# A change to a kernel

A Trainium2 kernel in Tile. Each change is traced through the code before it is run; then its result is given, and at the end why.

## The inputs

From the reference program:

~~~python
D_MODEL = 1024
BATCH = 1
SEQ = 512
DEPTH = 2
HEAD_DIM = 64
H_FOX = 8
H_SB = 8
N_HEADS = H_FOX + H_SB
MIX_WIDTH = N_HEADS * HEAD_DIM
ATTN_IN = 3 * MIX_WIDTH + H_FOX
CONV_WIDTH = D_MODEL
CONV_K = 3
FFN_CONV_K = 3
D_FF = 2816
Q_BLOCK = 128
N_ATTN = (DEPTH + 1) // 2
N_CONV = DEPTH // 2
EPS = 1e-6
kernel_name = 'fox_stickbreak_shortconv_hybrid'
_drawn_inputs = setup_inputs
def setup_inputs(seed: int = 0) -> dict:
    key = jax.random.key(seed)
    ks = jax.random.split(key, 20)
    f32 = jnp.float32
    out_scale = (2 * DEPTH) ** -0.5
    def normal(k, shape, scale):
        return scale * jax.random.normal(k, shape, f32)
    def gain(k, shape):
        return 1.0 + 0.05 * jax.random.normal(k, shape, f32)
    x = jax.random.normal(ks[0], (BATCH, SEQ, D_MODEL), f32)
    attn_norm = gain(ks[1], (N_ATTN, D_MODEL))
    attn_w_in = normal(ks[2], (N_ATTN, D_MODEL, ATTN_IN), D_MODEL ** -0.5)
    attn_f_bias = jnp.linspace(1.0, 6.0, H_FOX, dtype=f32)[None, :] + normal(ks[3], (N_ATTN, H_FOX), 0.1)
    fox_q_gain = gain(ks[4], (N_ATTN, HEAD_DIM))
    fox_k_gain = gain(ks[5], (N_ATTN, HEAD_DIM))
    sb_q_gain = gain(ks[6], (N_ATTN, HEAD_DIM))
    sb_k_gain = gain(ks[7], (N_ATTN, HEAD_DIM))
    attn_w_out = normal(ks[8], (N_ATTN, MIX_WIDTH, D_MODEL), out_scale * MIX_WIDTH ** -0.5)
    conv_norm = gain(ks[9], (N_CONV, D_MODEL))
    conv_w_in = normal(ks[10], (N_CONV, D_MODEL, 3 * CONV_WIDTH), D_MODEL ** -0.5)
    conv_kernel = normal(ks[11], (N_CONV, CONV_K, CONV_WIDTH), CONV_K ** -0.5)
    conv_w_out = normal(ks[12], (N_CONV, CONV_WIDTH, D_MODEL), out_scale * CONV_WIDTH ** -0.5)
    ffn_norm = gain(ks[13], (DEPTH, D_MODEL))
    ffn_w_up = normal(ks[14], (DEPTH, D_MODEL, 2 * D_FF), D_MODEL ** -0.5)
    ffn_conv = normal(ks[15], (DEPTH, FFN_CONV_K, 2 * D_FF), FFN_CONV_K ** -0.5)
    ffn_w_down = normal(ks[16], (DEPTH, D_FF, D_MODEL), out_scale * D_FF ** -0.5)
    return {
        'x': x,
        'attn_norm': attn_norm, 'attn_w_in': attn_w_in, 'attn_f_bias': attn_f_bias,
        'fox_q_gain': fox_q_gain, 'fox_k_gain': fox_k_gain,
        'sb_q_gain': sb_q_gain, 'sb_k_gain': sb_k_gain, 'attn_w_out': attn_w_out,
        'conv_norm': conv_norm, 'conv_w_in': conv_w_in, 'conv_kernel': conv_kernel,
        'conv_w_out': conv_w_out,
        'ffn_norm': ffn_norm, 'ffn_w_up': ffn_w_up, 'ffn_conv': ffn_conv, 'ffn_w_down': ffn_w_down,
    }
def setup_inputs(seed=0):
    import zlib
    import numpy as np
    out = dict(_drawn_inputs(seed))
    spreads = {}
    factors = {'attn_norm': 2.715,
     'fox_q_gain': 8.0,
     'fox_k_gain': 8.0,
     'sb_q_gain': 7.914,
     'sb_k_gain': 8.0,
     'ffn_norm': 2.938,
     'conv_norm': 3.864}
    for name, (base, spread) in spreads.items():
        noise = np.random.default_rng([zlib.crc32(name.encode()), seed]).standard_normal(out[name].shape)
        drawn = base * np.exp(spread * noise) if base else spread * noise
        out[name] = __import__('jax').numpy.asarray(drawn.astype(out[name].dtype))
    for name, factor in factors.items():
        out[name] = (out[name] * factor).astype(out[name].dtype)
    return out
~~~

## The kernel

This version passes the check below. Parts that the changes do not touch are left out, as marked.

~~~python
from contextlib import ExitStack
import concourse.bass as bass
import concourse.tile as tile
from concourse import mybir
from concourse._compat import with_exitstack
from concourse.masks import make_identity
F32 = mybir.dt.float32
F32R = mybir.dt.float32r
BF16 = mybir.dt.bfloat16
I32 = mybir.dt.int32
AF = mybir.ActivationFunctionType
ALU = mybir.AluOpType
AX = mybir.AxisListType
P = 128
S = 512
NB = S // P
D = 1024
ND = D // P
DFF = 2816
NF = DFF // P
HD = 64
EPS = 1e-6
MASKED = -1.0e30
CHUNK = 1056
# ... lines 25 to 31 stand in the diff
        self.turn, self.since = turn, 0.0
class Op:
    def __init__(self, engine, us, fn, rank, mode):
        self.engine, self.us, self.fn, self.rank, self.mode = engine, us, fn, rank, mode
        self.deps, self.slots, self.start, self.done = [], [], None, None
# ... lines 37 to 43 stand in the diff
        self.rings[name] = (size, [], strict)
    def op(self, engine, us, fn, r=(), w=(), rank=0.0, mode=None, ahead=()):
        o = Op(engine, us, fn, rank, mode or ("full" if engine == "PE" else None))
        o.ahead, o.index = list(ahead), len(self.ops)
        seen = set()
        for key in r:
            seen.update(self.wrote.get(key, ()))
        for key in w:
            seen.update(self.wrote.get(key, ()))
            seen.update(self.read.get(key, ()))
        for key in r:
            self.read.setdefault(key, []).append(o)
        for key in w:
            self.wrote[key], self.read[key] = [o], []
        o.deps = [d for d in self.ops if d in seen] if len(seen) > 8 else list(seen)
        for key in (*r, *w):
            slot = key if isinstance(key, Slot) else key[0] if isinstance(key, tuple) and isinstance(key[0], Slot) else None
            if slot is not None and slot not in o.slots:
                o.slots.append(slot)
                slot.ops.append(o)
        self.ops.append(o)
        return o
    def lands(self, o, on):
# ... lines 67 to 79 stand in the diff
    def order(self):
        left = {o: len(o.deps) for o in self.ops}
        users = {}
        for o in self.ops:
            for d in o.deps:
                users.setdefault(d, []).append(o)
        waiting = {}
        for o in self.ops:
            if not left[o]:
                waiting.setdefault(o.engine, []).append(o)
        free, mode, stream, table, out = {}, [None], [0.0], "sigmoid", []
        self.at = {}
        while any(waiting.values()):
            best = None
            for engine, ops in waiting.items():
# ... lines 95 to 106 stand in the diff
                        found.append((t, o))
# ... lines 108 to 117 stand in the diff
            t, o = best
            engine, us = o.engine, o.us
            if engine == "PE":
                if mode[0] not in (None, o.mode):
                    us += self.SWITCH
                mode[0] = o.mode
            if engine == "ACT" and o.mode not in (None, table):
                us += self.TABLE
                table = o.mode
            o.start = t
            free[engine] = t + us
            o.done = t + us + self.AFTER[engine]
            if engine == "SP":
                stream[0] = max(stream[0], t + 2.8) + us * 1.1
                free[engine] = t + 0.5
                o.done = stream[0] + 0.1
            for slot in (*o.slots, *o.ahead):
                if slot.number is None:
                    slot.since = self.room(slot)
                    slot.number = len(self.rings[slot.ring][1])
                    self.rings[slot.ring][1].append(slot)
            self.chunk = max(self.chunk, getattr(o, "chunk", 0))
            waiting[engine].remove(o)
            out.append(o)
            for u in users.get(o, ()):
                left[u] -= 1
                if not left[u]:
                    waiting.setdefault(u.engine, []).append(u)
        assert len(out) == len(self.ops), "operations left"
        return out
    def issue(self):
        for o in self.order():
            for slot in (*o.slots, *o.ahead):
                if slot.tile is None:
                    slot.tile = slot.make()
            o.fn()
@with_exitstack
def trunk(
    ctx: ExitStack,
    tc: tile.TileContext,
    x, attn_norm, attn_w_in, attn_f_bias, fox_q_gain, fox_k_gain, sb_q_gain, sb_k_gain,
    attn_w_out, conv_norm, conv_w_in, conv_kernel, conv_w_out, ffn_norm, ffn_w_up,
    ffn_conv, ffn_w_down, out,
):
    nc = tc.nc
    act, dve, pe, pool = nc.scalar, nc.vector, nc.tensor, nc.gpsimd
    const = ctx.enter_context(tc.tile_pool(name="const", bufs=1))
    wp = ctx.enter_context(tc.tile_pool(name="wp", bufs=3))
    work = ctx.enter_context(tc.tile_pool(name="work", bufs=2))
    tiny = ctx.enter_context(tc.tile_pool(name="tiny", bufs=4))
    n_ps, pools = [0], {}
    def bank(tag):
        n_ps[0] += 1
        ps = pools["ps"]
        return ps.tile([P, S], F32, tag=tag, name=f"ps{tag}{n_ps[0]}", bufs={"a": 2, "b": 4, "c": 2}[tag])
    def f32(ap):
        return ap.bitcast(F32)
    blank = tiny.tile([P, P], BF16, tag="blank", name="blank", bufs=1)
    nc.vector.memset(blank, 0.0)
    first = const.tile([8, P], F32, tag="first", name="first")
    act.dma_start(first, attn_norm[0].rearrange("(t p) -> t p", p=P))
    heads_in = const.tile([4, P], F32, tag="heads_in", name="heads_in")
    f_bias = const.tile([P, 8], F32, tag="f_bias", name="f_bias")
    for i, g in enumerate((fox_q_gain, fox_k_gain, sb_q_gain, sb_k_gain)):
        nc.gpsimd.dma_start(heads_in[i:i + 1, :].rearrange("o (j d) -> o j d", j=2), g[:, None, :].to_broadcast([1, 2, HD]))
    warm = tiny.tile([P, 1], F32, tag="warm", name="warm", bufs=1)
    act.activation(warm, blank[:, 0:1], AF.Sigmoid)
    ident = const.tile([P, P], F32, tag="ident", name="ident")
    make_identity(nc, ident)
    eye = const.tile([P, S], BF16, tag="eye", name="eye")
    pool.memset(eye, 0.0)
    ident16 = eye[:, S - P:S]
    make_identity(nc, ident16)
    mask = const.tile([P, P], BF16, tag="mask", name="mask")
    pool.memset(mask, 0.0)
    pool.affine_select(out=mask, in_=mask, pattern=[[-1, P]], compare_op=ALU.is_ge, fill=MASKED, base=0, channel_multiplier=1)
    head_ones = const.tile([P, 2, 32], F32, tag="head_ones", name="head_ones")
    pool.memset(head_ones, 0.0)
    for i in range(2):
        for e in range(2):
            pool.memset(head_ones[e * HD:(e + 1) * HD, i, 2 * i + e:2 * i + e + 1], 1.0)
    ones = const.tile([P, 1], F32, tag="ones", name="ones")
    pool.memset(ones, 1.0)
    gains = const.tile([P, 48], F32, tag="gains", name="gains")
    taps = const.tile([P, 4 * 66], F32, tag="taps", name="taps")
    first_gains = const.tile([P, 8], F32, tag="first_gains", name="first_gains")
    head_gains = const.tile([P, 4], F32, tag="head_gains", name="head_gains")
    def gain_of(norm, f):
        return gains[:, norm + f:norm + f + 1]
    def ffn_tap(layer, j, t):
        i = (layer * 3 + j) * 44 + t
        return taps[:, i:i + 1]
    def conv_tap(j, t):
        i = 24 + j * 8 + t
        return gains[:, i:i + 1]
    def behind(later, earlier):
        tc.add_manual_dep(
            later.ins, earlier.ins.name,
            mybir.DependencyInfo(mybir.DependencyClass.NoSync, mybir.DependencyReason.DATA), reason="order",
        )
    clock, later, fillers, quota = [0.0], [], [], [0.0]
    def spend(us):
        clock[0] += us
        while later and later[0][0] <= clock[0]:
            later.pop(0)[2]()
    def after(us, fn):
        later.append((clock[0] + us, len(later), fn))
        later.sort(key=lambda e: e[0])
    def flush():
        while later:
            later.pop(0)[2]()
    def fill(us):
        quota[0] += us
        while quota[0] > 0 and fillers:
            before = clock[0]
            if next(fillers[0], None) is None:
                fillers.pop(0)
            quota[0] -= clock[0] - before
# ... lines 236 to 238 left out
    wanted, ready, at, halve = [], [], [0], {}
    def want(dram, k0, nk, c0, n, *more):
        wanted.append((dram, k0, nk, (c0, n) + more))
    def load(i):
        dram, k0, nk, parts = wanted[i]
        n = sum(parts[1::2])
        raw = wp.tile([P, CHUNK], F32, tag="raw", name=f"raw{i}")
        hi = wp.tile([P, CHUNK], F32R, tag="whi", name=f"whi{i}", bufs=3)
        lo = wp.tile([P, CHUNK], F32R, tag="wlo", name=f"wlo{i}", bufs=3)
# ... lines 248 to 254 left out
        def part(a, b):
            at_ = slice(a * n, b * n)
            made = act.activation(hi[:, at_], raw[:, at_], AF.Copy)
            dve.tensor_tensor(lo[:, at_], raw[:, at_], f32(hi[:, at_]), op=ALU.subtract)
            return made
        halve[i] = part, nk
        return [t[:, 0:nk * n].rearrange("p (k c) -> p k c", c=n) for t in (hi, lo)]
    def split_all(i, last=None):
        part, nk = halve.pop(i)
        made = part(0, nk)
        if last is not None:
            behind(made, last)
    def weights(ahead=AHEAD):
        while len(ready) < min(len(wanted), at[0] + 1 + ahead):
            ready.append(load(len(ready)))
            split_all(len(ready) - 1)
        at[0] += 1
        return ready[at[0] - 1]
# ... lines 273 to 278 left out
    def mm3(acc, w, rhs, first, last):
        hi, lo = (turns(x) for x in rhs)
        pe.matmul(acc, w[0], hi, start=first, stop=False)
# ... lines 282 to 284 left out
    h = const.tile([P, ND, S], F32, tag="h", name="h")
    hs_hi = const.tile([P, ND, S], F32R, tag="hs_hi", name="hs_hi")
    hs_lo = const.tile([P, ND, S], F32R, tag="hs_lo", name="hs_lo")
    class Norm:
        def __init__(self, name, base, acc=True):
            self.name, self.base = name, base
            self.row, self.held = None, []
            self.acc = work.tile([P, S], F32, tag="y", name=f"nacc_{name}") if acc else None
        def feed(self, f, src):
            g = gain_of(self.base, f)
# ... lines 295 to 302 left out
        def scale_steps(self, sums):
            made = {}
            def mean():
                made["v"] = tiny.tile([P, NB], F32, tag="nv", name=f"nv_{self.name}")
                self.col = const.tile([P, NB], F32, tag="ncol", name=f"ncol_{self.name}", bufs=2)
                dve.tensor_scalar(made["v"], sums, 1.0 / D, EPS, op0=ALU.mult, op1=ALU.add)
            return [mean] + rsqrt(lambda: self.col, lambda: made["v"], NB, self.name)
        def scale(self, sums):
            for step in self.scale_steps(sums):
                step()
            after(NROWS, self.spread)
        def spread(self):
            self.row = rowp.tile([P, S], F32, tag="nrow", name=f"nrow_{self.name}")
            t = bank("c")
            for b in range(NB):
                pe.transpose(t[:, b * P:(b + 1) * P], self.col[:, b:b + 1].to_broadcast([P, P]), ident)
            act.activation(self.row, t, AF.Copy)
            for fn in self.held:
                fn()
        def scaled(self, fn):
            if self.row is None:
# ... lines 324 to 334 left out
    def rsqrt(dst, v, n, name):
        have = {}
        def t(tag, dt=F32):
            return tiny.tile([P, n], dt, tag=f"{tag}{n}", name=f"{tag}_{name}")
# ... lines 339 to 358 left out
        steps = [half, shifted, guess]
        for i in range(3):
            steps += [square, product, lambda i=i: better(i == 2)]
        return steps
# ... lines 363 to 384 left out
    for o in range(ND):
        for part in (2, 1, 0):
            want(conv_w_in[0], 0, 8, part * D + o * P, P)
# ... lines 388 to 399 left out
    def choose():
        one = const.tile([P, 4, 4], F32, tag="one", name="one")
        pool.memset(one, 0.0)
        for j in range(4):
            for e in range(2):
                pool.affine_select(
                    out=one[:, j, :], in_=one[:, j, :], pattern=[[-1, 4]], compare_op=ALU.not_equal,
                    fill=1.0, base=-(e * HD + 4 * j), channel_multiplier=1,
                )
        both = const.tile([P, 2, 4], F32, tag="both", name="both")
        pool.tensor_tensor(both, one[:, 0::2, :], one[:, 1::2, :], op=ALU.add)
        two = const.tile([P, 4, 2], F32, tag="two", name="two")
        pool.tensor_tensor(two, one[:, :, 0:2], one[:, :, 2:4], op=ALU.add)
        by = const.tile([P, 4], F32, tag="by", name="by")
        pool.tensor_tensor(by, two[:, :, 0], two[:, :, 1], op=ALU.add)
        cols = const.tile([P, 4], F32, tag="cols", name="cols")
# ... lines 416 to 418 left out
        sel = {n: cols[:, i:i + 1] for i, n in enumerate(("hi", "lo", "q", "-k"))}
# ... lines 420 to 422 left out
    gate = const.tile([P, NB, 8], F32, tag="gate", name="gate")
    def mm3_rhs(acc, lhs, w, first, last):
        pe.matmul(acc, lhs[0], w[0], start=first, stop=False)
        pe.matmul(acc, lhs[0], w[1], start=False, stop=False)
        pe.matmul(acc, lhs[1], w[0], start=False, stop=last)
    rx2 = const.tile([P, NB], F32, tag="rx2", name="rx2")
# ... lines 429 to 431 left out
    def load_small():
# ... lines 433 to 437 left out
        for layer in range(2):
            rows = ffn_conv[layer].rearrange("j (t p) -> (j t) p", p=P)
            for half in range(2):
                q.dma_start(taps_in()[:, 2 * layer + half, :], rows[66 * half:66 * (half + 1), :])
    plan = Plan()
    attn = ExitStack()
    ap_ = attn.enter_context(tc.tile_pool(name="attn", bufs=1))
    aps = attn.enter_context(tc.tile_pool(name="aps", bufs=2, space=bass.MemoryType.PSUM))
    names = [0]
    def ring(name, size, pool_, shape, dt=F32, tag=None):
        plan.ring(name, size, name not in ("acc", "turn", "y", "sq"))
# ... lines 449 to 452 left out
        def slot():
# ... lines 454 to 457 left out
    score_ = ring("score", 2, aps, [P, 2, S])
# ... lines 459 to 475 left out
    dl = ap_.tile([P, 4, S], F32R, tag="dl", name="dl")
    dr = ap_.tile([P, S], F32R, tag="dr", name="dr")
# ... lines 478 to 485 left out
    def PE(us, fn, **k):
        return plan.op("PE", us, fn, **k)
    def series(steps, r, w, rank, us=0.075):
        for i, fn in enumerate(steps):
            names[0] += 1
            key = ("series", names[0])
            DVE(us, fn, r=r, w=[key] if i < len(steps) - 1 else [key, *w], rank=rank)
            r = [key]
    CORE, FILLER, EVICT = 0.0, 10000.0, -2.0
    class Weights:
# ... lines 496 to 510 left out
        def load(self, dram, k0, per, cols, i):
# ... lines 512 to 521 left out
            at_ = slice(i * per * n, (i + 1) * per * n)
            plan.op("SP", per * n * P * 4 / 340e3, dma, w=[(self.raw, i)], rank=self.number)
            ACT(act_us(per * n), lambda: act.activation(self.hi.tile[:, at_], self.raw.tile[:, at_], AF.Copy),
                r=[(self.raw, i)], w=[(self.hi, i)], rank=self.rank)
            DVE(dve_us(per * n), lambda: dve.tensor_tensor(
                self.lo.tile[:, at_], self.raw.tile[:, at_], f32(self.hi.tile[:, at_]), op=ALU.subtract),
                r=[(self.raw, i), (self.hi, i)], w=[(self.lo, i)], rank=self.rank)
        def rank(self, plan_):
            return URGENT if self.number <= plan_.chunk + 1 else CORE + 5000.0 + self.number
# ... lines 531 to 533 left out
        def get(self, k, c=slice(None)):
            return tuple(s.tile[:, k * self.n:(k + 1) * self.n][:, c] for s in (self.hi, self.lo))
    URGENT = -1.0
    def dense(bank_, at_, w, k, x, x_keys, first, last, seq, us=0.648, ahead=()):
        def fn():
            plan_at = bank_.tile
            mm3(plan_at, tuple(t[:, at_] for t in w.get(k)), x(), first, last)
        o = PE(us, fn, r=[*w.keys(k), *x_keys], w=[bank_], rank=FILLER + seq, ahead=ahead)
# ... lines 542 to 547 left out
    def load_x(q):
        for i in range(2):
# ... lines 550 to 552 left out
            plan.op("SP", 256 * 1024 / 340e3, dma, w=[(xs[i], q)], rank=0)
    t = turn_()
    PE(4.3, lambda t=t: [pe.matmul(t.tile[:, 0:P], blank, blank, start=True, stop=True) for _ in range(WARM)], w=[t], rank=-30000)
    t = turn_()
    PE(0.2, lambda t=t: pe.transpose(t.tile[:, 0:8], first, ident[0:8, 0:8]), w=[t], rank=-25000)
    DVE(0.1, lambda t=t: dve.tensor_copy(first_gains, t.tile[:, 0:8]), r=[t], w=["first_gains"], rank=-30)
    norm = Norm("n0", 0, acc=False)
    sums0 = const.tile([P, NB], F32, tag="sums0", name="sums0")
    def take(q):
        t = score_()
        for i in range(2):
# ... lines 564 to 567 left out
            PE(0.436, turns_, r=[(xs[0], q), (xs[1], q)], w=[(t, i)], rank=-20000 + f)
# ... lines 569 to 574 left out
    def take_residual(q):
# ... lines 576 to 578 left out
        def dma():
            for f in range(2):
                for i in range(4):
                    c = (2 * q + f) * P + 32 * i
                    with nc.allow_non_contiguous_dma(reason="blocks of 32 by 32"):
# ... lines 584 to 586 left out
        plan.op("SP", 4.0, dma, w=[t], rank=number)
# ... lines 588 to 592 left out
    def squares(b):
        ACT(1.0, lambda: act.activation(misc_at(2048, D), x_tok(b), AF.Square, accum_out=sums0[:, b:b + 1]),
            r=[(xs[b // 2], q) for q in range(4)] + [("hi", ND - 1)], w=[(misc, "sq")], rank=2)
        plan.wrote.setdefault("sums0", []).append(plan.ops[-1])
    def first_norm():
        def square():
            dve.tensor_tensor(rx2, norm.col, norm.col, op=ALU.mult)
        def part():
            dve.tensor_scalar(rx2, rx2, 1.0 / HD, None, op0=ALU.mult)
        series(norm.scale_steps(sums0) + [square, part], ["sums0"], ["rx2"], 2)
    ORDER = (4, 5, 6, 7, 0, 1, 2, 3)
    PLACE = {p: i for i, p in enumerate(ORDER)}
# ... lines 605 to 607 left out
    def project_head(i, w, seq, ahead):
        b = acc_()
        for k in range(ND):
            dense(b, slice(None), w, k, lambda k=k: x_of(k), [("hi", k), ("lo", k)], k == 0, k == ND - 1, seq,
                  ahead=ahead if k == 0 else ())
        return b
    def queries_keys(p, ws, seq):
        fox, at0 = p < 4, CORE + 100 * PLACE[p]
        kept, sqs, got = {}, {}, {}
        banks = {}
        if seq is None:
            b = [acc_() for _ in range(2)]
            for k in range(ND):
                for i in range(2):
                    dense(b[i], slice(None), ws[i], k, lambda k=k: x_of(k), [("hi", k), ("lo", k)], k == 0, k == ND - 1, -FILLER + 20 + k)
            banks = dict(enumerate(b))
        for i in range(2):
            fixed = i == 1 and not fox
# ... lines 626 to 630 left out
            g = head_gains[:, (0 if fox else 2) + (1 - i):][:, 0:1]
# ... lines 632 to 640 left out
            else:
                n = kept[i]
                ACT(0.49, lambda b=b, n=n: act.activation(halves_of(n.tile), sorted_(b.tile), AF.Copy), r=[b], w=[n], rank=EVICT)
                ACT(0.52, lambda n=n, sq=sq: act.activation(sq.tile, n.tile, AF.Square), r=[n], w=[sq], rank=at0)
# ... lines 645 to 650 left out
        PE(0.57, sums, r=[sqs[0], sqs[1]], w=[t_sum], rank=at0 + 2, mode="col", ahead=[mid])
        ACT(0.16, lambda: act.activation(mid.tile, t_sum.tile[:, 0:P], AF.Copy), r=[t_sum], w=[mid], rank=at0 + 2)
        PE(0.11, lambda: pe.transpose(t_sum.tile[:, P:2 * P], mid.tile, ident), r=[mid], w=[t_sum], rank=at0 + 2)
        made = {}
        def scaled():
            made["v"] = tiny.tile([P, NB, 4], F32, tag="qv", name=f"qv{p}")
            dve.tensor_tensor(
                made["v"], t_sum.tile[:, P:2 * P].rearrange("p (b c) -> p b c", b=NB)[:, :, 0:4], rx2[:, :, None].to_broadcast([P, NB, 4]), op=ALU.mult)
        DVE(0.09, scaled, r=[t_sum, "rx2"], w=[("v", p)], rank=at0 + 3)
# ... lines 660 to 663 left out
        def add():
            made["r"] = tiny.tile([P, NB, 2, 2], F32, tag="qr", name=f"qr{p}")
            dve.tensor_scalar(v_(), v_(), EPS, None, op0=ALU.add)
        def by_norm():
            rf = made["r"].rearrange("p b i h -> p b (i h)")
            dve.tensor_tensor(rf, rf, norm.col[:, :, None].to_broadcast([P, NB, 4]), op=ALU.mult)
        series([add] + rsqrt(r_, v_, 16, f"qk{p}") + [by_norm], [("v", p)], [("r", p)], at0 + 3)
        if not fox:
            s = q_scale[p] = scales_()
            DVE(0.075, lambda: dve.tensor_copy(s.tile[:, 0], made["r"][:, :, 1, :]), r=[("r", p)], w=[(s, 0)], rank=at0 + 6)
            DVE(0.075, lambda: dve.tensor_scalar(s.tile[:, 1], made["r"][:, :, 1, :], -1.0, None, op0=ALU.mult),
                r=[("r", p)], w=[(s, 1)], rank=at0 + 6)
        for i in kept:
            t, wide, n = turn_(), y_(), kept[i]
            def spread(wide=wide, i=i):
                pool.tensor_copy(
                    wide.tile.rearrange("p (b h d) -> p b h d", b=NB, h=2),
                    made["r"][:, :, i, :][:, :, :, None].to_broadcast([P, NB, 2, HD]))
            plan.op("POOL", 0.9, spread, r=[("r", p)], w=[wide], rank=at0 + 4)
            def rows(t=t, wide=wide):
# ... lines 684 to 686 left out
            PE(0.436, rows, r=[wide], w=[t], rank=at0 + 4, ahead=[hi, lo])
            g = head_gains[:, (0 if fox else 2) + (1 - i):][:, 0:1]
            DVE(0.66, lambda t=t, n=n, g=g: dve.scalar_tensor_tensor(
                n.tile, n.tile, g, t.tile, op0=ALU.mult, op1=ALU.mult), r=[t, "head_gains"], w=[n], rank=at0 + 5)
            ACT(0.52, lambda n=n, hi=hi: act.activation(hi.tile, n.tile, AF.Copy), r=[n], w=[hi], rank=at0 + 5)
            DVE(0.6, lambda n=n, hi=hi, lo=lo: dve.tensor_tensor(lo.tile, n.tile, f32(hi.tile), op=ALU.subtract), r=[n, hi], w=[lo], rank=at0 + 5)
# ... lines 693 to 696 left out
    def value_columns(g):
        hs_ = HEADS[g]
        cols = []
        for half in range(2):
            own = hs_[half * len(hs_) // 2:(half + 1) * len(hs_) // 2]
            for hd in own:
                if cols and cols[-2] + cols[-1] == 2 * D + hd * HD:
                    cols[-1] += HD
                else:
                    cols += [2 * D + hd * HD, HD]
# ... lines 707 to 709 left out
    def values(g, ws, seq):
        heads, v = HEADS[g], v_()
        n = len(heads) * HD
        for j, hd in enumerate(heads):
            v_at[hd] = v, j * HD
        extra = 8 if g == GATED else 0
        for b in range(NB):
            bank_ = acc_()
            tok = slice(b * P, (b + 1) * P)
            for k in range(ND):
                w = ws[k // 4]
                def fn(b=b, k=k, w=w, bank_=bank_, tok=tok):
                    mm3_rhs(bank_.tile[:, 0:n + extra], (hs_hi[:, k, tok], hs_lo[:, k, tok]), [turns(t) for t in w.get(k % 4)], k == 0, k == ND - 1)
                o = PE(3 * max(0.113, (n + extra) / 2400 + 0.004), fn, r=[*w.keys(k % 4), ("hi", k), ("lo", k)], w=[bank_], rank=FILLER + seq, ahead=[v])
                o.chunk = w.number
            def out_v(b=b, bank_=bank_):
                src = sorted_(bank_.tile[:, 0:n + extra])
                act.activation(
                    v.tile[:, b, 0:n].rearrange("p (two c) -> p two c", two=2), src[:, :, 0:n // 2], AF.Copy, scale=norm.col[:, b:b + 1])
            ACT(act_us(n) + 0.1, out_v, r=[bank_, "rx2"], w=[(v, b)], rank=EVICT)
            if g == GATED:
                def out_gate(b=b, bank_=bank_):
                    src = sorted_(bank_.tile[:, 0:n + extra])[:, :, n // 2:]
                    to, bias = (t.rearrange("p (two c) -> p two c", two=2) for t in (gate[:, b, :], f_bias))
                    dve.scalar_tensor_tensor(to, src, norm.col[:, b:b + 1], bias, op0=ALU.mult, op1=ALU.add)
                DVE(0.1, out_gate, r=[bank_, "rx2", "f_bias"], w=[("gate", b)], rank=EVICT)
    class Part:
        def __init__(self, slot, i):
            self.slot, self.i, self.key = slot, i, (slot, i)
        @property
        def tile(self):
            return self.slot.tile[:, self.i, :]
        @property
        def f(self):
            return f32(self.tile)
    def decay():
        m, a, up_, down, z, zz, q = (tiny.tile([P, NB, 8], F32, tag=n, name=n, bufs=1) for n in ("gm", "ga", "gu", "gd", "gz", "gzz", "gq"))
        t = turn_()
        wide, cum, hi, lo = (Part(room, i) for i in range(4))
        both = wide
        at0 = CORE + 250
        DVE(0.1, lambda: dve.scalar_tensor_tensor(a, gate, -1.0, gate, op0=ALU.mult, op1=ALU.max), r=[("gate", b) for b in range(NB)], w=["ga"], rank=at0)
        def soft():
            act.activation(up_, a, AF.Sigmoid)
            act.activation(down, a, AF.Sigmoid, scale=-1.0)
        ACT(0.2, soft, r=["ga"], w=["gs"], rank=at0, mode="sigmoid")
        steps = [
            lambda: dve.scalar_tensor_tensor(z, up_, 2.0, down, op0=ALU.mult, op1=ALU.add),
            lambda: dve.reciprocal(z, z),
            lambda: dve.tensor_tensor(z, z, down, op=ALU.mult),
            lambda: dve.tensor_tensor(zz, z, z, op=ALU.mult),
            lambda: dve.tensor_scalar(q, zz, 1.0 / 17, None, op0=ALU.mult),
        ]
        for c in (15, 13, 11, 9, 7, 5, 3):
            steps.append(lambda c=c: dve.scalar_tensor_tensor(q, q, 1.0 / c, zz, op0=ALU.add, op1=ALU.mult))
        steps += [
            lambda: dve.scalar_tensor_tensor(q, q, 1.0, z, op0=ALU.add, op1=ALU.mult),
            lambda: dve.tensor_scalar(m, gate, 0.0, None, op0=ALU.min),
            lambda: dve.scalar_tensor_tensor(m, q, -2.0, m, op0=ALU.mult, op1=ALU.add),
        ]
        series(steps, ["gs"], ["gm"], at0)
        plan.op("POOL", 0.6, lambda: pool.memset(wide.f, 0.0), w=[wide.key], rank=at0)
        def spread():
            to = wide.f.rearrange("p (b e c) -> p b e c", b=NB, e=2)
            for j in range(4):
                dve.tensor_copy(to[:, :, :, 4 * j:4 * j + 4], m.rearrange("p b (q e) -> p b e q", e=2))
        DVE(0.5, spread, r=["gm"], w=[wide.key], rank=at0)
        def turned():
            for b in range(NB):
                pe.transpose(t.tile[:, b * P:(b + 1) * P], wide.f[:, b * P:(b + 1) * P], ident)
        PE(0.436, turned, r=[wide.key], w=[t], rank=at0)
        DVE(1.15, lambda: dve.tensor_tensor_scan(cum.f, t.tile, wide.f, 0.0, op0=ALU.add, op1=ALU.bypass), r=[t, wide.key], w=[cum.key], rank=at0)
        ACT(0.52, lambda: act.activation(hi.tile, cum.f, AF.Copy), r=[cum.key], w=[hi.key], rank=at0)
        DVE(0.6, lambda: dve.tensor_tensor(lo.tile, cum.f, hi.f, op=ALU.subtract), r=[cum.key, hi.key], w=[lo.key], rank=at0)
        DVE(0.4, lambda: dve.tensor_scalar(lo.f, lo.f, sel["lo"], None, op0=ALU.mult), r=[lo.key], w=[lo.key], rank=at0)
        DVE(0.66, lambda: dve.scalar_tensor_tensor(both.f, hi.f, sel["hi"], lo.f, op0=ALU.mult, op1=ALU.add), r=[hi.key, lo.key], w=[both.key], rank=at0)
        for p in range(4):
            DVE(0.4, lambda p=p: dve.tensor_scalar(dl[:, p, :], both.f, sel["q", p], sel["k", p], op0=ALU.mult, op1=ALU.add), r=[both.key], w=[("dl", p)], rank=at0)
        DVE(0.4, lambda: dve.tensor_scalar(dr, both.f, sel["-k"], sel["q"], op0=ALU.mult, op1=ALU.add), r=[both.key], w=["dr"], rank=at0)
    def attend(p):
        fox, at0 = p < 4, CORE + 100 * PLACE[p] + 10
# ... lines 791 to 821 stand in the diff
                if fox:
                    top, total, inv = tops_(), totals_(), invs_()
                    DVE(dve_us(2 * n), lambda ss=ss, top=top, off=off, n=n: dve.reduce_max(
                        top.tile, ss.tile[:, :, off:off + n], axis=AX.X, negate=True), r=[ss], w=[top], rank=at_)
                    for e in range(2):
                        ACT(act_us(n) + 0.19, lambda ss=ss, e=e, top=top, total=total, off=off, n=n, w=ws[e]: act.activation(
                            w.tile[:, 0:n], ss.tile[:, e, off:off + n], AF.Exp, bias=top.tile[:, e:e + 1], accum_out=total.tile[:, e:e + 1]),
                            r=[ss, top], w=[ws[e], (total, e)], rank=at_, mode="exp")
                    DVE(0.09, lambda total=total, inv=inv: dve.reciprocal(inv.tile, total.tile), r=[(total, 0), (total, 1)], w=[inv], rank=at_)
                    for e in range(2):
                        DVE(dve_us(n, 0.52) + 0.06, lambda e=e, w=ws[e], inv=inv, n=n: dve.tensor_scalar(
                            w.tile[:, 0:n], w.tile[:, 0:n], inv.tile[:, e:e + 1], None, op0=ALU.mult), r=[inv], w=[ws[e]], rank=at_)
                else:
                    for e in range(2):
                        rest, w, scale = rest_(), ws[e], q_scale[p]
                        ACT(act_us(n) + 0.09, lambda ss=ss, e=e, rest=rest, off=off, n=n, b=b, scale=scale: act.activation(
                            rest.tile[:, 0:n], ss.tile[:, e, off:off + n], AF.Sigmoid, scale=scale.tile[:, 1, b, e:e + 1]),
                            r=[ss, (scale, 1)], w=[rest], rank=at_, mode="sigmoid")
                        ACT(act_us(n) + 0.09, lambda ss=ss, e=e, w=w, off=off, n=n, b=b, scale=scale: act.activation(
                            w.tile[:, 0:n - 1], ss.tile[:, e, off:off + n - 1], AF.Sigmoid, scale=scale.tile[:, 0, b, e:e + 1]),
                            r=[ss, (scale, 0)], w=[w], rank=at_, mode="sigmoid")
                        plan.op("POOL", 0.1, lambda w=w, n=n: pool.memset(w.tile[:, n - 1:n], 0.0), w=[(w, "end")], rank=at_)
                        def scan(rest=rest, n=n):
                            back = rest.tile[:, 1:n][:, ::-1]
                            dve.tensor_tensor_scan(back, back, eye[:, S - n + 1:S][:, ::-1], 0.0, op0=ALU.mult, op1=ALU.max)
                        DVE(0.06 + 2 * n / 960, scan, r=[rest], w=[rest], rank=at_)
                        DVE(dve_us(n), lambda rest=rest, w=w, n=n: dve.tensor_tensor(
                            w.tile[:, 0:n - 1], w.tile[:, 0:n - 1], rest.tile[:, 1:n], op=ALU.mult), r=[rest], w=[w], rank=at_)
                groups = ((0, 1),) if b < 2 else ((0,), (1,))
                for es in groups:
                    t = turn_()
                    def turned(t=t, es=es, b=b, ws=ws):
                        for i, e in enumerate(es):
                            for k in range(b + 1):
                                at_ = i * (b + 1) * P + k * P
                                pe.transpose(t.tile[:, at_:at_ + P], ws[e].tile[:, k * P:(k + 1) * P], ident)
                    PE(0.109 * (b + 1) * len(es), turned, r=[x_ for e in es for x_ in (ws[e], (ws[e], "end"))], w=[t], rank=at_ + 0.1, ahead=[pt])
# ... lines 859 to 861 left out
                    ACT(act_us(len(es) * n), copied, r=[t], w=[(pt, b, es[0])], rank=at_ + 0.1)
        bank_ = score_()
        i = PLACE[p]
        def weighed():
            for k in range(NB):
                for e in range(2):
                    v, at_ = v_at[2 * p + e]
                    pe.matmul(
                        bank_.tile[:, 0, :][e * HD:(e + 1) * HD, k * P:], v.tile[:, k, at_:at_ + HD], pt.tile[:, e, 4 * k:3 * k + NB, :],
                        start=k == 0, stop=k == NB - 1)
        PE(2.25, weighed, r=[(pt, b, e) for b in range(NB) for e in range(2) if b > 1 or e == 0]
           + [(v_at[2 * p + e][0], b) for e in range(2) for b in range(NB)], w=[bank_], rank=at0 + 5, mode="col")
        hi, j = big[i // 4], i % 4
        lo, lo_key = (o_lo0[:, j, :], ("o_lo", j)) if i < 4 else (dl[:, p, :], ("dl", p))
        ACT(0.48, lambda: act.activation(hi.tile[:, j, :], bank_.tile[:, 0, :], AF.Copy), r=[bank_], w=[(hi, j)], rank=EVICT)
        DVE(0.6, lambda: dve.tensor_tensor(lo, bank_.tile[:, 0, :], f32(hi.tile[:, j, :]), op=ALU.subtract), r=[bank_, (hi, j)], w=[lo_key], rank=EVICT)
    def output(g, ws, seq, done):
        for o in range(ND):
            b = acc_()
            w = ws[o // 2]
            for j in range(4):
                p = ORDER[4 * g + j]
                lo_key = ("o_lo", j) if g == 0 else ("dl", p)
                def x_(j=j, p=p):
                    return big[g].tile[:, j, :], (o_lo0[:, j, :] if g == 0 else dl[:, p, :])
                dense(b, slice((o % 2) * P, (o % 2 + 1) * P), w, j, x_, [(big[g], j), lo_key], j == 0, j == 3, seq)
            done(o, b)
    def residual(o, b):
        def fn():
            own = halves_of(h[:, o, :])
            dve.tensor_tensor(own, sorted_(b.tile), own, op=ALU.add)
# ... lines 893 to 913 left out
    def out_weights(g):
        rows = 4 - 4 * g
        return [Weights(w_out, rows, 4, (o * P, 2 * P)) for o in range(0, ND, 2)]
# ... lines 917 to 926 left out
    def head_gains_in():
        t = turn_()
        PE(0.2, lambda: pe.transpose(t.tile[:, 0:4], heads_in, ident[0:4, 0:4]), r=[("hi", 6)], w=[t], rank=9)
        def fn():
            dve.tensor_copy(head_gains, t.tile[:, 0:4])
            for i in (0, 2):
                dve.tensor_scalar(head_gains[:, i:i + 1], head_gains[:, i:i + 1], HD ** -0.5, None, op0=ALU.mult)
        DVE(0.4, fn, r=[t], w=["head_gains"], rank=1)
    head_gains_in()
    room, *big = [big_() for _ in range(3)]
# ... lines 937 to 940 left out
    def small_loads():
        plan.op("POOL", 9.0, lambda: nc.gpsimd.dma_start(f_bias, attn_f_bias.to_broadcast([P, 8])), w=["f_bias"], rank=0)
        plan.op("POOL", 13.0, load_small, w=[(misc, "small")], rank=1)
        t, t2 = turn_(), turn_()
        PE(0.2, lambda: pe.transpose(t.tile[:, 0:48], misc_at(0, P)[0:48, :], ident[0:48, 0:48]), r=[(misc, "small")], w=[t], rank=CORE + 40)
# ... lines 946 to 949 left out
        PE(0.4, turned, r=[(misc, "small")], w=[t2], rank=CORE + 40)
# ... lines 951 to 953 left out
    for i, p in enumerate(ORDER):
# ... lines 955 to 967 left out
    with tc.manual_schedule():
        plan.issue()
    for w in early:
        ready.append([w.view(t, 0, w.per) for t in (w.hi, w.lo)])
    attn.close()
    pools["ps"] = ctx.enter_context(tc.tile_pool(name="ps", bufs=3, space=bass.MemoryType.PSUM))
    rowp = ctx.enter_context(tc.tile_pool(name="rowp", bufs=1))
# ... lines 975 to 977 left out
    def residual_into(o, acc, nxt):
        own = halves_of(h[:, o, :])
        dve.tensor_tensor(own, sorted_(acc), own, op=ALU.add)
        nxt.feed(o, h[:, o, :])
    def scaled(y, acc, norm):
        dve.tensor_tensor(halves_of(y), sorted_(acc), halves_of(norm.row), op=ALU.mult)
    def up(layer, norm, a_hi, a_lo):
        def gate(j, accs):
            u = []
            for half, acc in enumerate(accs):
                y = work.tile([P, S], F32, tag="y", name=f"y{layer}{j}{half}")
                scaled(y, acc, norm)
                t = work.tile([P, S], F32, tag=f"u{half}", name=f"u{layer}{j}{half}", bufs=2 + half)
# ... lines 991 to 1003 left out
    with tc.tile_pool(name="mlp0", bufs=1) as mp:
# ... lines 1005 to 1017 left out
    with tc.tile_pool(name="mix", bufs=1) as mp:
        y_hi = mp.tile([P, ND, S], F32R, tag="y_hi", name="y_hi")
        y_lo = mp.tile([P, ND, S], F32R, tag="y_lo", name="y_lo")
        def mix(o, accs, norm):
# ... lines 1022 to 1027 left out
            t = work.tile([P, S], F32, tag="u1", name=f"ct{o}", bufs=3)
# ... lines 1029 to 1033 left out
        for o in range(ND):
            accs = []
            for part in range(3):
                accs.append(bank("bab"[part]))
# ... lines 1038 to 1047 left out
    with tc.tile_pool(name="mlp1", bufs=1) as mp:
        a_hi, a_lo = mlp_tiles(mp)
        up(1, norm, a_hi, a_lo)
        def turned_out(f):
            t = mp.tile([P, S], F32, tag="turned", name=f"turned{f}", bufs=2)
            dve.transpose(t, h[:, f, :])
            for i in range(4):
                c = f * P + 32 * i
                with nc.allow_non_contiguous_dma(reason="blocks of 32 by 32"):
# ... lines 1057 to 1059 left out
        for c in range(2):
            accs = [bank("ab"[b % 2]) for b in range(NB)]
            kept = {}
            def step(acc, k, b, w, cols=slice(0, S), first=0, last=NF - 1):
                tok = slice(b * P, (b + 1) * P)
# ... lines 1065 to 1071 left out
            def add(b, acc, cols=slice(0, S)):
                own = halves_of(kept[b][:, cols])
# ... lines 1074 to 1116 left out
~~~

## The check

Each version is built for the chip and then run in the instruction-level simulator with its race detector on. The run must end, and the outputs must be finite and agree with the reference within bounds. A version can fail by a data race, a semaphore race, a deadlock, NaN or inf, wrong values, a read of memory that it has not written, or a refusal by the build. The simulator fills memory that was never written with NaN and refuses most reads of bytes that still belong to an earlier tile. Tile gives a tile its slot at its first write; tiles of one tag take their slots in the order in which the code first writes them, while other ready work may be reordered; a deadlock over slots is found when the kernel is built. The race detector takes semaphore waits and drains, with what follows from them, as order. Queue order serves between TensorE's matmuls and transposes, except in the row-tile case below; on another engine it does not order a compute instruction's write after an earlier compute instruction's read, whatever the distance. It also counts as data races, when nothing orders them, two engines on one PSUM bank and 32-partition quadrant, reads included; two matmuls from different row tiles of one tiling mode into one bank and quadrant; and two Pool instructions in which different Q7 cores both read or both write the same 16 partitions, the cores being counted from each operand's start partition. A wait on an engine's compute instruction covers its earlier compute instructions. Most reads of SBUF or PSUM bytes last written under another tensor's name are refused, padding included.

## Change 1, to the kernel above

~~~diff
--- before.py
+++ after.py
@@ -25,7 +25,7 @@
 AHEAD = 2
 WARM = 36
 NSUMS, NROWS, SUM_STEP = 4.0, 3.0, 0.6
-UNITS = ((0, 1), (2,), (3,))
+VISITS = (((3,),), ((0, 1), (2,)))
 class Slot:
     def __init__(self, ring, make, turn):
         self.ring, self.make, self.tile, self.number, self.ops = ring, make, None, None, []
@@ -37,7 +37,7 @@
         self.ahead, self.index = [], 0
 class Plan:
     AFTER = {"PE": 0.21, "DVE": 0.12, "ACT": 0.15, "POOL": 0.1, "SP": 0.0}
-    SWITCH, TABLE = 0.09, 1.28
+    SWITCH, TABLE, HOLD = 0.19, 1.28, 4.0
     def __init__(self):
         self.ops, self.wrote, self.read, self.rings, self.chunk = [], {}, {}, {}, 0
     def ring(self, name, size, strict):
@@ -67,13 +67,13 @@
         if on == o.engine == "PE":
             return o.start
         return o.done + (0.02 if on == "PE" and o.engine in ("ACT", "DVE") else 0.0)
-    def room(self, slot):
+    def room(self, slot, more=0):
         size, taken, strict = self.rings[slot.ring]
-        if strict and slot.turn != len(taken):
+        if strict and slot.turn != len(taken) + more:
             return None
-        if len(taken) < size:
+        if len(taken) + more < size:
             return 0.0
-        before = taken[len(taken) - size]
+        before = taken[len(taken) + more - size]
         if any(o.start is None for o in before.ops):
             return None
         return max(o.done for o in before.ops)
@@ -95,12 +95,14 @@
                 found = []
                 for o in ops:
                     t = max([free.get(engine, 0.0)] + [self.lands(d, engine) for d in o.deps])
+                    asked = {}
                     for slot in (*o.slots, *o.ahead):
                         room = slot.since
                         if slot.number is None:
-                            room = self.room(slot)
+                            room = self.room(slot, asked.get(slot.ring, 0))
                             if room is None:
                                 break
+                            asked[slot.ring] = asked.get(slot.ring, 0) + 1
                         if slot in o.slots:
                             t = max(t, room)
                     else:
@@ -108,10 +110,16 @@
                 if not found:
                     continue
                 soon = min(t for t, _ in found) + 0.03
-                t, o = min(
-                    ((t, o) for t, o in found if t <= soon),
-                    key=lambda e: (engine != "PE" or e[1].mode == "full" or e[1].mode != mode[0],
-                                   e[1].rank(self) if callable(e[1].rank) else e[1].rank, e[1].index))
+                def first(e):
+                    t, o = e
+                    rank = o.rank(self) if callable(o.rank) else o.rank
+                    if engine != "PE" or mode[0] is None:
+                        return 0, 0, rank, o.index
+                    if mode[0] != "full":
+                        return o.mode == "full", o.mode != mode[0], rank, o.index
+                    ready = max([self.lands(d, engine) for d in o.deps] + [s.since for s in o.slots])
+                    return o.mode == "col" and t - ready < self.HOLD, 0, rank, o.index
+                t, o = min(((t, o) for t, o in found if t <= soon), key=first)
                 if best is None or t < best[0]:
                     best = t, o
             assert best is not None, "no operation can go on"
@@ -791,31 +799,43 @@
         (k_hi, k_lo), (q_hi, q_lo) = halves[p][0], halves[p][1]
         pt = pt_()
         steps = 4 if fox else 3
-        for unit in UNITS:
-            ss = score_()
-            offs = {b: sum((c + 1) * P for c in unit if c < b) for b in unit}
-            def scores(unit=unit, ss=ss, offs=offs):
-                for n_b, b in enumerate(unit):
-                    n, off = (b + 1) * P, offs[b]
-                    tok = slice(b * P, n)
-                    passes = [(q_hi, k_hi), (q_hi, k_lo), (q_lo, k_hi)]
-                    for step in range(steps):
-                        for e in range(2):
-                            rows = slice(e * HD, (e + 1) * HD)
-                            if step < 3:
-                                ql, kl = (s.tile for s in passes[step])
-                                ql, kl = ql[rows, tok], kl[rows, 0:n]
-                            else:
-                                ql, kl = dl[rows, p, tok], dr[rows, 0:n]
-                            pe.matmul(ss.tile[:, e, off:off + n], ql, kl, start=n_b == 0 and step == 0,
-                                      stop=not fox and step == 2 and n_b == len(unit) - 1, skip_group_check=True)
+        tiles = {}
+        for visit in VISITS:
+            for unit in visit:
+                tiles[unit] = score_(), {b: sum((c + 1) * P for c in unit if c < b) for b in unit}
+            def scores(visit=visit):
+                for unit in visit:
+                    ss, offs = tiles[unit]
+                    for n_b, b in enumerate(unit):
+                        n, off = (b + 1) * P, offs[b]
+                        tok = slice(b * P, n)
+                        passes = [(q_hi, k_hi), (q_hi, k_lo), (q_lo, k_hi)]
+                        for step in range(steps):
+                            for e in range(2):
+                                rows = slice(e * HD, (e + 1) * HD)
+                                if step < 3:
+                                    ql, kl = (s.tile for s in passes[step])
+                                    ql, kl = ql[rows, tok], kl[rows, 0:n]
+                                else:
+                                    ql, kl = dl[rows, p, tok], dr[rows, 0:n]
+                                pe.matmul(ss.tile[:, e, off:off + n], ql, kl, start=n_b == 0 and step == 0,
+                                          stop=not fox and step == 2 and n_b == len(unit) - 1, skip_group_check=True)
                 if fox:
-                    for n_b, b in enumerate(unit):
-                        for e in range(2):
-                            at_ = offs[b] + b * P
-                            pe.matmul(ss.tile[:, e, at_:at_ + P], ident16, mask, start=False, stop=n_b == len(unit) - 1, skip_group_check=True)
-            us = sum(steps * ((b + 1) * P / 2400 + 0.025 if b else 0.133) for b in unit) + (len(unit) * 0.13 + 0.09 if fox else 0.0)
-            PE(us, scores, r=[q_hi, q_lo, k_hi, k_lo] + ([("dl", p), "dr"] if fox else []), w=[ss], rank=at0 + 0.2 * unit[0], mode="row")
+                    for unit in visit:
+                        ss, offs = tiles[unit]
+                        for n_b, b in enumerate(unit):
+                            for turn in range(2):
+                                for e in range(2):
+                                    at_ = offs[b] + b * P
+                                    part = (e + turn) % 2
+                                    rows = slice(part * HD, (part + 1) * HD)
+                                    pe.matmul(ss.tile[:, e, at_:at_ + P], ident16[rows, :], mask[rows, :], start=False,
+                                              stop=turn == 1 and n_b == len(unit) - 1, skip_group_check=True)
+            blocks = [b for unit in visit for b in unit]
+            us = sum(steps * ((b + 1) * P / 2400 + 0.016 if b else 0.1) + (0.14 if fox else 0.0) for b in blocks)
+            PE(us, scores, r=[q_hi, q_lo, k_hi, k_lo] + ([("dl", p), "dr"] if fox else []), w=[tiles[unit][0] for unit in visit],
+               rank=at0 + 0.2 * blocks[0], mode="row")
+        for unit, (ss, offs) in tiles.items():
             for b in unit:
                 n, off, at_ = (b + 1) * P, offs[b], at0 + 0.2 * b
                 ws = [w_() for _ in range(2)]
~~~

### Trace

1. The diff, hunk by hunk.
- Hunk 1: `UNITS` becomes `VISITS = (((3,),), ((0, 1), (2,)))`. Block 3 comes first; units (0,1) and (2,) share one PE op.
- Hunk 2: `SWITCH` 0.09 to 0.19, new `HOLD = 4.0`. Planner constants.
- Hunk 3: `room(slot, more)` counts slots already asked for by the same op, indexing `taken[len(taken) + more - size]`.
- Hunk 4: `asked` feeds `more`, per ring, over `(*o.slots, *o.ahead)`.
- Hunk 5: new key `first`, which reads `s.since` and alters the PE issue order.
- Hunk 6: `score_` slots ([P, 2, S] fp32 in PSUM pool `aps`) are made per unit before their readers. The mask matmul is split into 64-row halves `ident16[rows, :]`, `mask[rows, :]`, with `part = (e + turn) % 2`.

2. Score ring, by hand. `ring("score", 2, aps, [P, 2, S])`: each slot is 2 × 512 × 4 B = 4 KiB per partition, two banks, `e` picking the bank. The ring is strict, since "score" is not in `("acc", "turn", "y", "sq")`. Creation order per pair p: A = (3,), B = (0,1), C = (2,), then `bank_ = score_()` for `weighed`. Turns are L, L+1, L+2, L+3.
- Visit 1 needs turn L: `slot.turn == len(taken)`.
- Visit 2 asks B with more=0 (index len−2, the slot before A) and C with more=1 (turn L+2 = len+1; index len−1, which is A).
- A's readers (`reduce_max`, `Exp` or `Sigmoid`, `r=[ss...]`) depend only on visit 1, so they can start without B or C.
- `weighed` needs B's readers started, and it depends on them through `pt` anyway.
Can the index leave the list? Only with more ≥ size; here more = 1 and size = 2.

3. Commit path. After selection, `slot.since = self.room(slot)` runs per slot with an append between. For B: len = L+1, before = taken[L−1]. After the append len = L+2 = C's turn, before = taken[L] = A, whose ops have all started. No `None` lands in `since`. In `first`, `s.since` is 0.0 from the constructor for unnumbered slots, so `max` gets floats; `o.deps` or `o.slots` is non-empty for every PE op printed (`w=[t]`, `w=[bank_]`). All branches return 4-tuples of comparable values.

4. Does the stricter `asked` rule stall the plan elsewhere? Ops with more than one new slot to look at include `ahead=[hi, lo]` in `rows`, and `ahead` on `dense`. In a strict ring the passing code tested both against the same `len(taken)`, which two different turns cannot both meet, so such pairs sat in different rings. In a non-strict ring the rule demands more slots be finished, matching the real need. The ring definitions are in lines 459 to 475, left out.

5. A's readers also need `w_()`, `tops_()`, `rest_()` slots. These are made in `for unit, (ss, offs) in tiles.items()`, dict order (3,), (0,1), (2,). Block 3 takes the first turns, so its `ws` do not queue behind blocks that need visit 2. Its transposes take `turn_` slots (non-strict) and `ahead=[pt]`; from the third pair on, `pt` waits on an earlier pair's `weighed`, which does not need this pair's score slots, as its turn is earlier. No cycle appears.

6. Tile's slots. `issue` makes both tiles B and C before `o.fn()`; each gets its slot at first write. B is written first, then C, in code order. C takes A's memory; its release depends on A's readers on DVE and ACT, all issued before visit 2 because `room` required their start. PE stalls mid-visit at most until they finish. Those readers need `ws` slots of block 3 whose earlier occupants' transposes were likewise planned earlier on PE. The wait resolves.

7. Score matmuls. Unit (0,1): offs {0: 0, 1: 128}; b=0 writes columns 0:128, b=1 writes 128:384. Unit (2,): 0:384. Unit (3,): 0:512, one full bank. `start=n_b == 0 and step == 0` holds per tile and per e. Row tile e (partitions 0:64 or 64:128) writes bank e only. In visit 2, B's last matmul (rows 64:128, B bank 1) is followed by C's first (rows 0:64, C bank 0): a different bank.

8. Mask values. `at_ = offs[b] + b*P`: b=0 gives 0, b=1 gives 256, b=2 gives 256, b=3 gives 384, the diagonal block each time. `ident16[rows, :].T @ mask[rows, :]` gives mask row m for output partition m in `rows`, and zero elsewhere. Two turns add both halves, so each element receives its mask value once. `start=False` accumulates, since the Trainium skill, PSUM — Partial Sum Buffer, states that a matmul without `first_mm` adds where an earlier matmul set the bit, and the score matmuls wrote those columns after the bank's one `start`. Operands are bf16 SBUF starting at partition 0 or 64, both alike. The arithmetic holds.

9. Mask ordering. First fox pair is p=0 (PLACE 4), visit 1, b=3, columns 384:512, all 128 output partitions:
- step 3, e=0: rows 0:64, bank 0; e=1: rows 64:128, bank 1.
- turn 0, e=0: part 0, rows 0:64, bank 0.
- turn 0, e=1: part 1, rows 64:128, bank 1.
- turn 1, e=0: part 1, rows 64:128, bank 0.
- turn 1, e=1: part 0, rows 0:64, bank 1.
Bank 0 is now written by row tile 0 and, two instructions later, by row tile 64, with the same tile shape (K = 64, M = 128), on the same columns and quadrants. Bank 1 gets the mirror. Before the change the mask matmul spanned 128 rows, a different tiling mode, and each bank saw a single row tile of the 64-row mode.

10. What orders these pairs? All sit in one `scores` function on the PE queue, with no `behind`, wait or drain printed between them. The Trainium skill, PSUM — Partial Sum Buffer, says different row tiles may not access one bank at once, that software must synchronise them, and that such a pair raised the collision error. Tile gives two TensorE instructions queue order only, and the check states that queue order does not serve across row tiles and that this pair counts as a data race. The single matmul between them, on the other bank, is no wait: the Trainium skill, TensorE: Matmul & The Clock Gate, has matmuls in different row groups starting about 4 ns apart and running concurrently. The same pattern recurs in visit 2 for b=0, 1, 2, where b=0's turn 1 (rows 64:128, bank 0) is also followed by b=1's turn 0 (rows 0:64, bank 0), and for p=1, 2, 3.

11. Remaining places. `stop` falls on turn 1 of the last block of each unit, once per bank. `weighed` reads `(pt, b, e)` keys independent of block order. The non-fox pairs p=4..7 run no mask matmuls, so they should go through first. PSUM and SBUF use are unchanged: the ring size stays 2.

12. Weighing. The planner changes should build, with a residual risk of a stall or a new schedule-dependent fault in lines left out. The mask split puts two row tiles of one mode into one bank and quadrant with only queue order, on every schedule. The forecast is a data race, reported at the first fox pair's turn-1 mask matmul into `ss.tile[:, 0, 384:512]`.

Verdict before the run: it fails with a data race (chance of passing: 10 in 100).

### Result

The version failed with a data race.

~~~text
PsumBankConflict: PSUM bank conflict (core 0): PE WRITE(score_418_1951) and the earlier PE WRITE(score_418_1951) both use PSUM bank 2, partitions 0-31, and nothing orders them: the earlier instruction is PE instruction #924 and engine PE is only synchronized with PE instructions through #888. PSUM collision: two Tensor Engine matmuls from different row tiles (stationary operands at SBUF partitions 0 and 64, tiling mode 64x128) write the same PSUM bank quadrant (partitions 0-127 and 0-127) without ordering. The PE array runs different row tiles of one tiling mode concurrently; on trn2 this is NRT error 1004 (PSUM_COLLISION) at 4 or more fp32 columns per matmul and silently wrong sums at 1-2 columns.
Prior Instruction I-1960 :  PE Matmult out=[dt.float32@score_418_1951_set+384:[[1024, 128], [1, 128]]] in=[dt.bfloat16@mask_90_set:[[128, 64], [1, 128]], dt.bfloat16@eye_84_set+384:[[512, 64], [1, 128]]] start_tensor_calc=False stop_tensor_calc=False tile_size=(64, 128) tile_position=(0, 0) ldweights=False 
Current Instruction I-1962 :  PE Matmult out=[dt.float32@score_418_1951_set+384:[[1024, 128], [1, 128]]] in=[dt.bfloat16@mask_90_set+8192:[[128, 64], [1, 128]], dt.bfloat16@eye_84_set+33152:[[512, 64], [1, 128]]] start_tensor_calc=False stop_tensor_calc=True tile_size=(64, 128) tile_position=(64, 0) ldweights=False 
~~~

## Trying a fix

Steps 9 and 10 found it: I-1960 is turn 0 and I-1962 turn 1 of e=0, tile positions (0, 0) and (64, 0), both at score_418_1951 column 384 in bank 2. PE #924 has no order beyond #888. One 128-row matmul per bank supplies both halves without this pair.

~~~diff
--- before.py
+++ after.py
@@ -825,11 +825,7 @@
                         ss, offs = tiles[unit]
                         for n_b, b in enumerate(unit):
-                            for turn in range(2):
-                                for e in range(2):
-                                    at_ = offs[b] + b * P
-                                    part = (e + turn) % 2
-                                    rows = slice(part * HD, (part + 1) * HD)
-                                    pe.matmul(ss.tile[:, e, at_:at_ + P], ident16[rows, :], mask[rows, :], start=False,
-                                              stop=turn == 1 and n_b == len(unit) - 1, skip_group_check=True)
+                            for e in range(2):
+                                at_ = offs[b] + b * P
+                                pe.matmul(ss.tile[:, e, at_:at_ + P], ident16, mask, start=False, stop=n_b == len(unit) - 1, skip_group_check=True)
             blocks = [b for unit in visit for b in unit]
             us = sum(steps * ((b + 1) * P / 2400 + 0.016 if b else 0.1) + (0.14 if fox else 0.0) for b in blocks)
~~~

Each mask matmul again uses all 128 rows, as in the passing kernel, so only row tile e of the 64-row mode writes bank e. Each diagonal element still gets its mask once, and `stop` falls on the last mask matmul of each bank. Visits, slot counting and the new PE order stay. The time estimate is unchanged, so the planned order is too. The remaining risk is a slot stall or an unordered pair in the reordered plan that the first message hid. Chance of passing: 85 in 100.

The patched version passed the check.

To read the first message exactly: #924 is the earlier matmul of the pair, and PE was synchronized only with its own instructions through #888, so nothing ordered I-1962 after it. The pass confirms that the 128-row mask matmul removes the race, and with it the planner and visit hunks ran to the end together; none was tested alone, and the version was not run on a chip. The patch cures the fault. It gives up the split of the mask into 64-row tiles. The estimate `us` still charges 0.14 per fox block with no mode switch before the masks, so it could be mended too.

## Why change 1 failed

The deciding rule is in the message and in the check: two row tiles of one tiling mode may not write one bank and quadrant with only queue order between them. The passing kernel was protected because its mask matmul used all 128 rows, another tiling mode, and its score matmuls tie `rows` to `e`. At 128 fp32 columns a chip would raise error 1004 by the message (not run on a chip).

The trace in hindsight. Steps 9 and 10 decide and hold: the pair they named is the one reported. The failing run settles the build doubts of steps 2 to 6: the plan finished and Tile built a program. The patched version leaves the planner and the time estimates alone and ran to its end, so the planned order of these operations hid no later fault that the check finds. Step 4 rested on ring definitions left out, and steps 5 and 6 partly on the same.

To carry over. When a 128-row matmul is split into 64-row halves, list each half's operand start partition beside its output bank. Two row tiles of one tiling mode must not write one bank and quadrant with only queue order between them.
